# A change to a kernel

A Trainium2 kernel in Tile. Each change is traced through the code before it is run; then its result is given, and at the end why.

## The inputs

From the reference program:

~~~python
D_MODEL = 1024
BATCH = 1
SEQ = 512
DEPTH = 2
N_EVEN = (DEPTH + 1) // 2
N_ODD = DEPTH // 2
D_FF = 2816
POOL_WINDOWS = (2, 4, 8, 16)
POOL_GROUPS = len(POOL_WINDOWS)
POOL_DIM = D_MODEL // 2
POOL_GROUP_DIM = POOL_DIM // POOL_GROUPS
MLA_HEADS = 8
QK_NOPE_DIM = D_MODEL // 16
QK_ROPE_DIM = D_MODEL // 32
QK_HEAD_DIM = QK_NOPE_DIM + QK_ROPE_DIM
V_HEAD_DIM = D_MODEL // 16
Q_LORA_RANK = 3 * D_MODEL // 8
KV_LORA_RANK = D_MODEL // 4
ROPE_THETA = 10000.0
Q_BLOCK = 128
MIX_IN_EVEN = POOL_DIM + Q_LORA_RANK + KV_LORA_RANK + QK_ROPE_DIM
MIX_OUT_EVEN = POOL_DIM + MLA_HEADS * V_HEAD_DIM
CONV_DIM = D_MODEL
CONV_WIDTH = 3
NORM_EPS = 1e-6
kernel_name = "hybrid_pool_mla_shortconv_macaron"
_drawn_inputs = setup_inputs
def setup_inputs(seed: int = 0) -> dict:
    key = jax.random.key(seed)
    ks = iter(jax.random.split(key, 32))
    def dense(shape, fan_in):
        return jax.random.normal(next(ks), shape, jnp.float32) * (fan_in ** -0.5)
    def gain(shape):
        return 1.0 + 0.05 * jax.random.normal(next(ks), shape, jnp.float32)
    return {
        "x": jax.random.normal(next(ks), (BATCH, SEQ, D_MODEL), jnp.float32),
        "ffn1_norm": gain((DEPTH, D_MODEL)),
        "ffn1_w_gate": dense((DEPTH, D_MODEL, D_FF), D_MODEL),
        "ffn1_w_up": dense((DEPTH, D_MODEL, D_FF), D_MODEL),
        "ffn1_w_down": dense((DEPTH, D_FF, D_MODEL), D_FF),
        "mix_norm": gain((DEPTH, D_MODEL)),
        "ffn2_norm": gain((DEPTH, D_MODEL)),
        "ffn2_w_gate": dense((DEPTH, D_MODEL, D_FF), D_MODEL),
        "ffn2_w_up": dense((DEPTH, D_MODEL, D_FF), D_MODEL),
        "ffn2_w_down": dense((DEPTH, D_FF, D_MODEL), D_FF),
        "a_w_in": dense((N_EVEN, D_MODEL, MIX_IN_EVEN), D_MODEL),
        "a_q_a_norm": gain((N_EVEN, Q_LORA_RANK)),
        "a_w_q_up": dense((N_EVEN, Q_LORA_RANK, MLA_HEADS * QK_HEAD_DIM), Q_LORA_RANK),
        "a_kv_a_norm": gain((N_EVEN, KV_LORA_RANK)),
        "a_w_kv_up": dense((N_EVEN, KV_LORA_RANK, MLA_HEADS * (QK_NOPE_DIM + V_HEAD_DIM)), KV_LORA_RANK),
        "a_q_head_norm": gain((N_EVEN, QK_HEAD_DIM)),
        "a_k_head_norm": gain((N_EVEN, QK_HEAD_DIM)),
        "a_w_pool": dense((N_EVEN, POOL_GROUPS, POOL_GROUP_DIM, POOL_GROUP_DIM), POOL_GROUP_DIM),
        "a_pool_scale": gain((N_EVEN, POOL_DIM)),
        "a_w_out": dense((N_EVEN, MIX_OUT_EVEN, D_MODEL), MIX_OUT_EVEN),
        "c_w_in": dense((N_ODD, D_MODEL, 3 * CONV_DIM), D_MODEL),
        "c_conv_w": dense((N_ODD, CONV_WIDTH, CONV_DIM), CONV_WIDTH),
        "c_w_out": dense((N_ODD, CONV_DIM, D_MODEL), CONV_DIM),
    }
def setup_inputs(seed=0):
    import zlib
    import numpy as np
    out = dict(_drawn_inputs(seed))
    spreads = {}
    factors = {'a_q_a_norm': 8.0,
     'a_kv_a_norm': 5.918,
     'a_q_head_norm': 8.0,
     'a_k_head_norm': 8.0,
     'ffn2_norm': 7.751,
     'a_pool_scale': 7.855}
    for name, (base, spread) in spreads.items():
        noise = np.random.default_rng([zlib.crc32(name.encode()), seed]).standard_normal(out[name].shape)
        drawn = base * np.exp(spread * noise) if base else spread * noise
        out[name] = __import__('jax').numpy.asarray(drawn.astype(out[name].dtype))
    for name, factor in factors.items():
        out[name] = (out[name] * factor).astype(out[name].dtype)
    return out
~~~

## The kernel

This version passes the check below. Parts that the changes do not touch are left out, as marked.

~~~python
from contextlib import ExitStack
import numpy as np
import concourse.bass as bass
import concourse.tile as tile
from concourse import mybir
from concourse._compat import with_exitstack
from concourse.masks import make_identity
F32 = mybir.dt.float32
F32R = mybir.dt.float32r
AF = mybir.ActivationFunctionType
ALU = mybir.AluOpType
AX = mybir.AxisListType
P = 128
D = 1024
T = 512
FF = 2816
NK = D // P
NF = FF // P
NT = T // P
EPS = 1e-6
H = 8
DN = 64
DR = 32
DQK = DN + DR
DV = 64
QL = 384
KVL = 256
WINDOWS = (2, 4, 8, 16)
SCALE = DQK ** -0.5
CH = 1024
MASKED = -3.0e38
@with_exitstack
def trunk(ctx: ExitStack, tc: tile.TileContext, a, out):
    nc = tc.nc
    const = ctx.enter_context(tc.tile_pool(name="const", bufs=1))
    xp = ctx.enter_context(tc.tile_pool(name="xp", bufs=1))
    wp = ctx.enter_context(tc.tile_pool(name="wp", bufs=4))
    tp = ctx.enter_context(tc.tile_pool(name="tp", bufs=2))
    sp = ctx.enter_context(tc.tile_pool(name="sp", bufs=3))
    pp = ctx.enter_context(tc.tile_pool(name="pp", bufs=6, space=bass.MemoryType.PSUM))
    def bank(tag="bank", bufs=None):
        return pp.tile([P, 512], F32, tag=tag, name=tag, bufs=bufs)
    def held():
        return bank("held", 2)
    x = [xp.tile([P, T], F32, tag=f"x{k}", name=f"x{k}") for k in range(NK)]
    gains = const.tile([P, 6, NK], F32, name="gains")
    nc.scalar.dma_start(out=gains, in_=a["gains"])
    ones = const.tile([P, 2], F32, name="ones")
    nc.vector.memset(ones, 1.0)
    eps = const.tile([P, 1], F32, name="eps")
    nc.vector.memset(eps, EPS)
    ident = const.tile([P, P], F32, name="ident")
    make_identity(nc, ident)
    chunks = []
    for l in range(2):
        for f in ("ffn1", "ffn2"):
            if f == "ffn2":
                if l == 0:
                    chunks += [(a["a_lat"][j], CH) for j in range(5)]
                    chunks += [(a["a_kr"], NK * DR)]
                    chunks += [(a["a_u"][j], CH) for j in reversed(range(4))]
                    chunks += [(a["a_w_out"][j, :, :CH // 2], CH // 2) for j in range(NK)]
                    chunks += [(a["a_w_out"][j, :, CH // 2:], CH // 2) for j in range(NK)]
                else:
                    for j in range(NK):
                        chunks += [(a["c_w_in"][s * NK + j], CH) for s in (1, 2, 0)]
                    chunks += [(a["c_w_out"][j], CH) for j in range(NK)]
            for j in range(NF):
                chunks += [(a[f + "_w_gate"][l, j], CH), (a[f + "_w_up"][l, j], CH)]
            for m in range(NK):
                for k0 in range(0, NF, NK):
                    n = min(NK, NF - k0) * P
                    chunks += [(a[f + "_w_down"][l, m, :, k0 * P:k0 * P + n], n)]
    ready = []
    used = [0]
    def split(raw, hi, lo):
        nc.scalar.copy(hi, raw)
        nc.vector.tensor_sub(lo, raw, hi.bitcast(F32))
    def weights(ahead=3):
        i = used[0]
        used[0] += 1
        while len(ready) < min(i + ahead, len(chunks)):
            src, n = chunks[len(ready)]
            raw = wp.tile([P, CH], F32, tag="raw", name="raw", bufs=2)
            nc.sync.dma_start(out=raw[:, :n], in_=src)
            hi = wp.tile([P, CH], F32R, tag="whi", name="whi")
            lo = wp.tile([P, CH], F32R, tag="wlo", name="wlo")
            split(raw[:, :n], hi[:, :n], lo[:, :n])
            ready.append((hi, lo))
        return ready[i]
    def mm3(ps, wh, wl, ah, al, start, stop):
        nc.tensor.matmul(ps, wh, ah, start=start, stop=False)
        nc.tensor.matmul(ps, wh, al, start=False, stop=False)
        nc.tensor.matmul(ps, wl, ah, start=False, stop=stop)
    def column(ps, w, act, first=True, last=True):
        wh, wl = w
        for k, (ah, al) in enumerate(act):
            s = slice(k * P, (k + 1) * P)
            mm3(ps, wh[:, s], wl[:, s], ah, al, first and k == 0, last and k == len(act) - 1)
    xs = [None] * NK
    class Norm:
        acc = None
    def scaled(k, which):
        g = gains[:, which, k:k + 1]
        xh = xp.tile([P, T], F32R, tag=f"xh{k}", name=f"xh{k}")
        xl = xp.tile([P, T], F32R, tag=f"xl{k}", name=f"xl{k}")
        nc.scalar.activation(xh, x[k], AF.Copy, scale=g)
        nc.vector.scalar_tensor_tensor(xl, x[k], g, xh.bitcast(F32), ALU.mult, ALU.subtract)
        xs[k] = (xh, xl)
    def squares(k):
        sq = tp.tile([P, T], F32, tag="sq", name="sq")
        nc.scalar.activation(sq, x[k], AF.Square)
        if k == 0:
            Norm.acc = tp.tile([P, T], F32, tag="acc", name="acc", bufs=1)
            nc.gpsimd.tensor_copy(Norm.acc, sq)
        else:
            nc.gpsimd.tensor_add(Norm.acc, Norm.acc, sq)
    def norm_in(k, which):
        scaled(k, which)
        squares(k)
    def begin():
        half = CH // 2
        pair = []
        for i in range(2):
            src, n = chunks[i]
            pair.append((src, wp.tile([P, CH], F32, tag="raw", name="raw", bufs=2),
                         wp.tile([P, CH], F32R, tag="whi", name="whi"),
                         wp.tile([P, CH], F32R, tag="wlo", name="wlo")))
            ready.append(pair[-1][2:])
        def w(i, e):
            c = slice(e * half, (e + 1) * half)
            src, raw, hi, lo = pair[i]
            nc.sync.dma_start(out=raw[:, c], in_=src[:, c])
            return lambda: split(raw[:, c], hi[:, c], lo[:, c])
        def load(k):
            nc.sync.dma_start(out=x[k], in_=a["x"][k])
            return lambda: scaled(k, 0)
        idle = tp.tile([P, T], mybir.dt.bfloat16, tag="sq", name="idle")
        nc.vector.memset(idle, 0.0)
        warm = held()
        for _ in range(10):
            nc.tensor.matmul(warm, idle[:, :P], idle, start=True, stop=True)
        for f in [w(0, 0), load(0), load(1), w(1, 0), load(2), load(3), w(0, 1), load(4), w(1, 1),
                  load(5), load(6), load(7)]:
            f()
        g, u = bank(), bank()
        (gh, gl), (uh, ul) = weights(), weights()
        for k in range(NK):
            s = slice(k * P, (k + 1) * P)
            mm3(g, gh[:, s], gl[:, s], *xs[k], k == 0, k == NK - 1)
            mm3(u, uh[:, s], ul[:, s], *xs[k], k == 0, k == NK - 1)
        return g, u
    def rsqrt(v, n, tag):
        s = sp.tile([P, n], F32, tag=tag + "s", name="s")
        nc.scalar.activation(s, v, AF.Sqrt)
        r0 = sp.tile([P, n], F32, tag=tag + "r", name="r0")
        nc.vector.reciprocal(r0, s)
        c = sp.tile([P, n], F32, tag=tag + "c", name="c")
        nc.vector.tensor_mul(c, r0, r0)
        nc.vector.tensor_mul(c, c, v)
        nc.vector.tensor_scalar(c, c, -0.5, 1.5, ALU.mult, ALU.add)
        r = sp.tile([P, n], F32, tag=tag, name="r")
        nc.vector.tensor_mul(r, r0, c)
        return r
    def token_sums(ps, acc):
        for i in range(NT):
            nc.tensor.matmul(ps[:, 2 * i:2 * i + 2], acc[:, i * P:(i + 1) * P], ones,
                             start=True, stop=True)
    def norm_columns():
        ps = held()
        token_sums(ps, Norm.acc)
        v = sp.tile([P, NT], F32, tag="nv", name="nv")
        nc.vector.tensor_scalar(v, ps[:, 0:2 * NT:2], 1.0 / D, EPS, ALU.mult, ALU.add)
        return rsqrt(v, NT, "n")
    def norm_rows(r):
        rb = tp.tile([P, NT, P], F32, tag="rb", name="rb", bufs=1)
        nc.vector.tensor_copy(rb, r.unsqueeze(2).broadcast_to([P, NT, P]))
        ps = held()
        for i in range(NT):
            nc.tensor.matmul(ps[:, i * P:(i + 1) * P], rb[:, i, :], ident, start=True, stop=True)
        R = tp.tile([P, T], F32, tag="R", name="R", bufs=1)
        nc.scalar.copy(R, ps)
        return R
    def ffn(after, first=None):
        with tc.tile_pool(name="hp", bufs=1) as hp:
            R = None
            hs = []
            def product():
                ps = bank()
                column(ps, weights(), xs)
                return ps
            def pair():
                return product(), product()
            pairs = [first() if first else pair()]
            if first:
                pairs.append(pair())
                for k in range(NK):
                    squares(k)
                g = product()
                r = norm_columns()
            else:
                r = norm_columns()
                g = product()
            R = norm_rows(r)
            Rh = tp.tile([P, T], F32, tag="Rh", name="Rh", bufs=1)
            nc.scalar.mul(Rh, R, 0.5)
            pairs.append((g, product()))
            for j in range(NF):
                if len(pairs) < NF and j:
                    pairs.append(pair())
                g, u = pairs[j]
                t = tp.tile([P, T], F32, tag="t", name="t")
                nc.vector.tensor_mul(t, g, R)
                nc.scalar.activation(t, t, AF.Silu)
                hf = tp.tile([P, T], F32, tag="hf", name="hf")
                nc.vector.tensor_mul(hf, u, t)
                hh = hp.tile([P, T], F32R, tag=f"hh{j}", name=f"hh{j}")
                hl = hp.tile([P, T], F32R, tag=f"hl{j}", name=f"hl{j}")
                split(hf, hh, hl)
                hs.append((hh, hl))
            for m in range(NK):
                y = bank()
                for k0 in range(0, NF, NK):
                    k1 = min(NF, k0 + NK)
                    column(y, weights(), hs[k0:k1], k0 == 0, k1 == NF)
                if after is store and m == NK - 1:
                    halves(m, y, Rh)
                    break
                t = tp.tile([P, T], F32, tag="t", name="t")
                nc.vector.tensor_mul(t, y, Rh)
                nc.vector.tensor_add(x[m], x[m], t)
                after(m)
    def store(m):
        nc.sync.dma_start(out=out[m], in_=x[m])
    def halves(m, y, Rh):
        for e, eng in enumerate((nc.sync, nc.scalar)):
            c = slice(e * T // 2, (e + 1) * T // 2)
            t = tp.tile([P, T // 2], F32, tag="t", name="t")
            nc.vector.tensor_mul(t, y[:, c], Rh[:, c])
            nc.vector.tensor_add(x[m][:, c], x[m][:, c], t)
            eng.dma_start(out=out[m, :, c], in_=x[m][:, c])
    def even_mixer(after):
        with ExitStack() as es:
            mp = es.enter_context(tc.tile_pool(name="mp", bufs=1))
            def one(shape, name, dt=F32):
                return mp.tile(shape, dt, tag=name, name=name)
# ... lines 247 to 263 left out
            with tc.tile_pool(name="ap", bufs=1) as ap:
                def apt(shape, name, dt=F32):
                    return ap.tile(shape, dt, tag=name, name=name)
# ... lines 267 to 270 left out
                CS = apt([P, 2, 2, NT, DR], "CS")
# ... lines 272 to 277 left out
                for j in range(5):
                    n = H * DQK if j < 3 else H * (DN + DV)
                    raw = wp.tile([P, CH], F32, tag="raw", name="raw", bufs=2)
                    nc.sync.dma_start(out=raw[:, :n], in_=a["a_w_q_up"][j] if j < 3 else a["a_w_kv_up"][j - 3])
                    z = bank()
                    column(z, weights(), xs)
                    hi = ap.tile([P, n], F32R, tag=f"uph{j}", name=f"uph{j}")
                    lo = ap.tile([P, n], F32R, tag=f"upl{j}", name=f"upl{j}")
# ... lines 286 to 289 left out
                    if j == 1:
                        R = norm_rows(r)
                    zh = ap.tile([P, T], F32R, tag=f"zh{j}", name=f"zh{j}")
                    zl = ap.tile([P, T], F32R, tag=f"zl{j}", name=f"zl{j}")
# ... lines 294 to 297 left out
                    if j in (0, 3):
                        acc = (tp if j == 0 else ap).tile([P, T], F32, tag="acc", name="lacc", bufs=1)
                        nc.scalar.activation(acc, z, AF.Square)
                        accs.append(acc)
                    else:
                        sq = tp.tile([P, T], F32, tag="sq", name="sq")
# ... lines 304 to 317 left out
                for i in range(NT):
                    sq = tp.tile([P, T], F32, tag="sq", name="sq")
# ... lines 320 to 323 left out
                def rotate(eng, dst, src, w, shape, cs):
                    ta = ap.tile([P, H * DR], F32, tag="ra", name="ra", bufs=2)[:, :shape[1] * DR]
                    tb = ap.tile([P, H * DR], F32, tag="rbt", name="rbt", bufs=2)[:, :shape[1] * DR]
# ... lines 327 to 339 left out
                r2 = sp.tile([P, NT], F32, tag="r2", name="r2")
                nc.vector.tensor_mul(r2, r, r)
                v = sp.tile([P, 2, NT], F32, tag="lv", name="lv")
# ... lines 343 to 351 left out
                for i in range(NT):
# ... lines 353 to 374 left out
                    m = sp.tile([P, 2, H], F32, tag="hm", name="hm")
                    for hf in range(2):
                        sq = tp.tile([P, T], F32, tag="sq", name="sq")
# ... lines 378 to 380 left out
                    sq = tp.tile([P, T], F32, tag="sq", name="sq")
# ... lines 382 to 387 left out
                    F = sp.tile([P, 2, H], F32, tag="hF", name="hF")
# ... lines 389 to 404 left out
            cp = es.enter_context(tc.tile_pool(name="cp", bufs=1))
            mix = []
            for j in range(8):
                mix.append((cp.tile([P, T], F32R, tag=f"mh{j}", name=f"mh{j}"),
                            cp.tile([P, T], F32R, tag=f"ml{j}", name=f"ml{j}")))
            probs = [[cp.tile([P, 2 * (b + 1), 256], F32R, tag=f"p{b}{e}", name=f"p{b}{e}") for e in "hl"]
# ... lines 411 to 414 left out
            raw = wp.tile([P, CH], F32, tag="raw", name="raw", bufs=2)
            nc.sync.dma_start(out=raw[:, :4 * P], in_=a["a_w_pool"])
            wph, wpl = (cp.tile([P, 4 * P], F32R, tag=f"wp{e}", name=f"wp{e}") for e in range(2))
            split(raw[:, :4 * P], wph, wpl)
            def pooling():
                pooled = {}
                later = []
                def mapped(gi):
                    z = bank()
                    s = slice(gi * P, (gi + 1) * P)
                    mm3(z, wph[:, s], wpl[:, s], *pooled.pop(gi), True, True)
                    g = pcol[:, gi:gi + 1]
                    nc.scalar.activation(mix[gi][0], z, AF.Copy, scale=g)
                    nc.vector.scalar_tensor_tensor(mix[gi][1], z, g, mix[gi][0].bitcast(F32),
                                                   ALU.mult, ALU.subtract)
                def window(z, win):
                    u = tp.tile([P, T], F32, tag="t", name="u")
# ... lines 432 to 434 left out
                    while step < win:
                        nxt = tp.tile([P, T], F32, tag="sq", name="pw")
                        nc.gpsimd.tensor_copy(nxt[:, :step], cur[:, :step])
                        nc.gpsimd.tensor_add(nxt[:, step:], cur[:, step:], cur[:, :T - step])
                        cur = nxt
                        step *= 2
                    e = win - 1
                    po = tp.tile([P, T], F32, tag="hf", name="po")
                    nc.gpsimd.tensor_mul(po[:, :e], cur[:, :e], rcnt[:, :e])
                    nc.gpsimd.tensor_sub(po[:, :e], po[:, :e], u[:, :e])
                    return u, cur, po, e
                def means(gi, u, cur, po, e):
                    nc.vector.scalar_tensor_tensor(po[:, e:], cur[:, e:], 1.0 / (e + 1), u[:, e:],
                                                   ALU.mult, ALU.subtract)
                    pooled[gi] = mix[6 + gi % 2]
                    split(po, *pooled[gi])
# ... lines 451 to 464 left out
                open_y = {}
                def part(m, k0):
                    if k0:
                        open_y[m] = bank(), weights()
                    y, w = open_y[m]
                    column(y, [v[:, k0 * P:(k0 + 2) * P] for v in w], mix[k0:k0 + 2], k0 == 2, k0 == 0)
                    if not k0:
                        nc.vector.tensor_add(x[m], x[m], y)
# ... lines 473 to 485 left out
            def heads_in(h):
                res = []
                for w, src in ((0, qn), (1, kn)):
# ... lines 489 to 491 left out
                    hi = cp.tile([DQK, T], F32R, tag=f"qh{w}", name=f"qh{w}", bufs=2)
                    lo = cp.tile([DQK, T], F32R, tag=f"ql{w}", name=f"ql{w}", bufs=2)
# ... lines 494 to 498 left out
            def scores(n):
# ... lines 500 to 513 left out
                nm = sp.tile([P, 1], F32, tag="nm", name="nm")
                nc.vector.reduce_max(nm, ps[:, :w], axis=AX.X, negate=True)
                p = cp.tile([P, T], F32, tag="p", name="p", bufs=3)
                sm = sp.tile([P, 1], F32, tag="sm", name="sm")
                nc.scalar.activation(p[:, :w], ps[:, :w], AF.Exp, bias=nm, accum_out=sm)
                return p, sm, w
            def normalise(p, sm, w):
                rs = sp.tile([P, 1], F32, tag="rs", name="rs")
                nc.vector.reciprocal(rs, sm)
                nc.vector.tensor_scalar(p[:, :w], p[:, :w], rs, None, ALU.mult)
            def turned(n, p, w):
                h, i = divmod(n, NT)
                nb = i + 1
                ps = bank()
                for kt in range(nb):
                    nc.tensor.transpose(ps[:, kt * P:(kt + 1) * P], p[:, kt * P:(kt + 1) * P], ident)
                hi, lo = probs[i // 2]
                c = slice((i % 2) * P, (i % 2 + 1) * P)
                src = ps[:, :w].rearrange("p (k q) -> p k q", q=P)
                nc.scalar.copy(hi[:, :nb, c], src)
                nc.vector.tensor_sub(lo[:, :nb, c], src, hi[:, :nb, c].bitcast(F32))
# ... lines 535 to 555 left out
            N = H * NT
# ... lines 557 to 577 left out
    def odd_mixer(after):
        with tc.tile_pool(name="op", bufs=1) as op:
            cw = op.tile([P, 3, NK], F32, tag="cw", name="cw")
            nc.scalar.dma_start(out=cw, in_=a["c_conv_w"])
            vs = []
            for j in range(NK):
                gc = bank()
                column(gc, weights(), xs)
                if j == 0:
                    r = norm_columns()
                hh = bank()
                column(hh, weights(), xs)
                if j == 0:
                    R = norm_rows(r)
                    R2 = tp.tile([P, T], F32, tag="Rh", name="R2", bufs=1)
                    nc.vector.tensor_mul(R2, R, R)
                gb = bank()
                column(gb, weights(), xs)
                u = tp.tile([P, T], F32, tag="t", name="u")
                nc.vector.tensor_mul(u, gc, R2)
                nc.vector.tensor_mul(u, hh, u)
                y = tp.tile([P, T], F32, tag="hf", name="y")
                nc.vector.tensor_scalar(y, u, cw[:, 2, j:j + 1], None, ALU.mult)
                for s in (1, 2):
                    nc.vector.scalar_tensor_tensor(y[:, s:], u[:, :T - s], cw[:, 2 - s, j:j + 1], y[:, s:],
                                                   ALU.mult, ALU.add)
                b = tp.tile([P, T], F32, tag="sq", name="b")
                nc.vector.tensor_mul(b, gb, R)
                nc.vector.tensor_mul(b, b, y)
                vh = op.tile([P, T], F32R, tag=f"vh{j}", name=f"vh{j}")
                vl = op.tile([P, T], F32R, tag=f"vl{j}", name=f"vl{j}")
                split(b, vh, vl)
                vs.append((vh, vl))
            for m in range(NK):
                y = bank()
                column(y, weights(), vs)
                nc.vector.tensor_add(x[m], x[m], y)
                after(m)
    ffn(lambda m: norm_in(m, 1), begin)
    even_mixer(lambda m: norm_in(m, 2))
    ffn(lambda m: norm_in(m, 3))
    ffn(lambda m: norm_in(m, 4))
    odd_mixer(lambda m: norm_in(m, 5))
    ffn(store)
def _layout(i):
    def blocks(w, axis_out):
        k, n = w.shape[-2:]
        lead = w.shape[:-2]
        w = w.reshape(*lead, k // P, P, n // P, P)
        d = len(lead)
        w = w.transpose(*range(d), d + 2, d + 1, d, d + 3)
        return np.ascontiguousarray(w.reshape(*lead, n // P, P, k))
    def cols(v):
        v = v.reshape(*v.shape[:-1], v.shape[-1] // P, P)
        return np.ascontiguousarray(np.moveaxis(v, -1, 0))
    o = {"x": np.ascontiguousarray(i["x"][0].T).reshape(NK, P, T)}
    f1, mx, f2 = i["ffn1_norm"], i["mix_norm"], i["ffn2_norm"]
    o["gains"] = cols(np.stack([f1[0], mx[0], f2[0], f1[1], mx[1], f2[1]]))
    for f in ("ffn1", "ffn2"):
        for n in ("gate", "up", "down"):
            o[f"{f}_w_{n}"] = blocks(i[f"{f}_w_{n}"], n)
    w = i["a_w_in"][0]
    o["a_u"] = blocks(w[:, :512], 0)
    o["a_lat"] = blocks(w[:, 512:512 + QL + KVL], 0)
    o["a_kr"] = np.ascontiguousarray(w[:, 512 + QL + KVL:].reshape(NK, P, DR).transpose(1, 0, 2)).reshape(P, NK * DR)
    o["a_w_q_up"] = i["a_w_q_up"][0].reshape(3, P, H * DQK)
    kv = i["a_w_kv_up"][0].reshape(2, P, H, 2, DN)
    o["a_w_kv_up"] = np.ascontiguousarray(kv.transpose(0, 1, 3, 2, 4)).reshape(2, P, H * (DN + DV))
    o["a_lat_gain"] = cols(np.concatenate([i["a_q_a_norm"][0], i["a_kv_a_norm"][0]]))
    qk = np.stack([i["a_q_head_norm"][0], i["a_k_head_norm"][0]])
    o["a_head_gain_nope"] = np.ascontiguousarray(qk[:, :DN].T)
    o["a_head_gain_rope"] = np.ascontiguousarray(qk[:, DN:])
    o["a_w_pool"] = np.ascontiguousarray(i["a_w_pool"][0].transpose(1, 0, 2)).reshape(P, 4 * P)
    o["a_pool_scale"] = cols(i["a_pool_scale"][0])
    o["a_w_out"] = blocks(i["a_w_out"][0], 0)
    o["c_w_in"] = blocks(i["c_w_in"][0], 0)
    o["c_w_out"] = blocks(i["c_w_out"][0], 0)
    o["c_conv_w"] = cols(i["c_conv_w"][0])
    inv = np.float32(10000.0) ** (-np.arange(0, DR, 2, dtype=np.float32) / np.float32(DR))
    ang = np.arange(T, dtype=np.float32)[:, None] * inv[None, :]
    cs = np.stack([np.cos(ang), np.sin(ang)]).astype(np.float32)
    cs = np.concatenate([cs, cs], axis=-1).reshape(2, NT, P, DR)
    o["rope"] = np.ascontiguousarray(cs.transpose(2, 0, 1, 3))
    o["rcnt"] = (1.0 / np.arange(1, 17)).astype(np.float32)
    return o
def kernel(**inputs):
# ... lines 664 to 667 left out
    for name, v in _layout({k: np.asarray(v) for k, v in inputs.items()}).items():
        arrays[f"in_{name}"] = v
        aps[name] = nc.dram_tensor(f"in_{name}", v.shape, mybir.dt.from_np(v.dtype), kind="ExternalInput").ap()
    out = nc.dram_tensor("out_0", (NK, P, T), F32, kind="ExternalOutput").ap()
# ... lines 672 to 677 left out
~~~

## The check

Each version is built for the chip and then run in the instruction-level simulator with its race detector on. The run must end, and the outputs must be finite and agree with the reference within bounds. A version can fail by a data race, a semaphore race, a deadlock, NaN or inf, wrong values, a read of memory that it has not written, or a refusal by the build. The simulator fills memory that was never written with NaN and refuses most reads of bytes that still belong to an earlier tile. Tile gives a tile its slot at its first write; tiles of one tag take their slots in the order in which the code first writes them, while other ready work may be reordered; a deadlock over slots is found when the kernel is built. The race detector takes semaphore waits and drains, with what follows from them, as order. Queue order serves between TensorE's matmuls and transposes, except in the row-tile case below; on another engine it does not order a compute instruction's write after an earlier compute instruction's read, whatever the distance. It also counts as data races, when nothing orders them, two engines on one PSUM bank and 32-partition quadrant, reads included; two matmuls from different row tiles of one tiling mode into one bank and quadrant; and two Pool instructions in which different Q7 cores both read or both write the same 16 partitions, the cores being counted from each operand's start partition. A wait on an engine's compute instruction covers its earlier compute instructions. Most reads of SBUF or PSUM bytes last written under another tensor's name are refused, padding included.

## Change 1, to the kernel above

~~~diff
--- before.py
+++ after.py
@@ -28,13 +28,17 @@
 WINDOWS = (2, 4, 8, 16)
 SCALE = DQK ** -0.5
 CH = 1024
+NP = NF // 2
+HT = T // 2
+GROUPS = ((0, 4), (4, 8), (8, 11))
 MASKED = -3.0e38
 @with_exitstack
 def trunk(ctx: ExitStack, tc: tile.TileContext, a, out):
     nc = tc.nc
     const = ctx.enter_context(tc.tile_pool(name="const", bufs=1))
     xp = ctx.enter_context(tc.tile_pool(name="xp", bufs=1))
-    wp = ctx.enter_context(tc.tile_pool(name="wp", bufs=4))
+    wp = ctx.enter_context(tc.tile_pool(name="wp", bufs=3))
+    hx = ctx.enter_context(tc.tile_pool(name="hx", bufs=16))
     tp = ctx.enter_context(tc.tile_pool(name="tp", bufs=2))
     sp = ctx.enter_context(tc.tile_pool(name="sp", bufs=3))
     pp = ctx.enter_context(tc.tile_pool(name="pp", bufs=6, space=bass.MemoryType.PSUM))
@@ -42,7 +46,8 @@
         return pp.tile([P, 512], F32, tag=tag, name=tag, bufs=bufs)
     def held():
         return bank("held", 2)
-    x = [xp.tile([P, T], F32, tag=f"x{k}", name=f"x{k}") for k in range(NK)]
+    xt = xp.tile([P, NK, T], F32, tag="x", name="x")
+    x = [xt[:, k] for k in range(NK)]
     gains = const.tile([P, 6, NK], F32, name="gains")
     nc.scalar.dma_start(out=gains, in_=a["gains"])
     ones = const.tile([P, 2], F32, name="ones")
@@ -51,42 +56,106 @@
     nc.vector.memset(eps, EPS)
     ident = const.tile([P, P], F32, name="ident")
     make_identity(nc, ident)
+    RAW = 4
+    sums = [None]
+    def split(raw, hi, lo):
+        nc.scalar.copy(hi, raw)
+        nc.vector.tensor_sub(lo, raw, hi.bitcast(F32))
+    def raw_tile(name="raw"):
+        return wp.tile([P, CH], F32, tag="raw", name=name, bufs=RAW)
+    class Chunk:
+        def __init__(self, src, n):
+            self.src, self.n = src, n
+        def load(self):
+            self.raw = raw_tile()
+            nc.sync.dma_start(out=self.raw[:, :self.n], in_=self.src)
+        def halves(self):
+            hi = wp.tile([P, CH], F32R, tag="whi", name="whi")
+            lo = wp.tile([P, CH], F32R, tag="wlo", name="wlo")
+            split(self.raw[:, :self.n], hi[:, :self.n], lo[:, :self.n])
+            return hi, lo
+    class Seven(Chunk):
+        def __init__(self, unit, step, srcs, n):
+            self.unit, self.step, self.srcs, self.n = unit, step, srcs, n
+        def get(self, q):
+            t = raw_tile(f"a{q}")
+            nc.sync.dma_start(out=t[:, :self.n], in_=self.srcs[q])
+            self.unit[q] = t[:, :self.n]
+        def load(self):
+            for q in {"P1": (0,), "P6": (2, 3), "P2": (1,)}.get(self.step, ()):
+                self.get(q)
+        def halves(self):
+            u, n = self.unit, self.n
+            if self.step == "P6":
+                u["s"] = sums[0].tile([P, CH], F32, tag="st", name="as", bufs=2)[:, :n]
+                nc.vector.tensor_add(u["s"], u[2], u[3])
+                u["t"] = sums[0].tile([P, CH], F32, tag="st", name="at", bufs=2)[:, :n]
+                nc.vector.tensor_add(u["t"], u[0], u["s"])
+            elif self.step == "P7":
+                nc.vector.tensor_add(u[2], u[0], u[2])
+            elif self.step == "P3":
+                nc.vector.tensor_add(u["t"], u[1], u["t"])
+            self.raw = u[{"P1": 0, "P5": "s", "P6": "t", "P2": 1, "P7": 2, "P3": "t", "P4": 3}[self.step]]
+            return super().halves()
+    def seven(srcs, n):
+        unit = {}
+        return {s: Seven(unit, s, srcs, n) for s in ("P1", "P6", "P5", "P7", "P2", "P3", "P4")}
+    def staggered(kinds, full):
+        order = [(0, "P1")]
+        for i, kind in enumerate(kinds):
+            order += [(i, s) for s in ("P6", "P5", "P7", "P2")]
+            tail = [(i, "P3"), (i, "P4")]
+            if i + 1 == len(kinds) or i == full:
+                order += tail + [(i + 1, "P1")] * (i + 1 < len(kinds))
+            else:
+                order += [(i + 1, "P1")] + tail
+        return order
     chunks = []
+    plans = {}
     for l in range(2):
         for f in ("ffn1", "ffn2"):
             if f == "ffn2":
                 if l == 0:
-                    chunks += [(a["a_lat"][j], CH) for j in range(5)]
-                    chunks += [(a["a_kr"], NK * DR)]
-                    chunks += [(a["a_u"][j], CH) for j in reversed(range(4))]
-                    chunks += [(a["a_w_out"][j, :, :CH // 2], CH // 2) for j in range(NK)]
-                    chunks += [(a["a_w_out"][j, :, CH // 2:], CH // 2) for j in range(NK)]
+                    chunks += [Chunk(a["a_lat"][j], CH) for j in range(5)]
+                    chunks += [Chunk(a["a_kr"], NK * DR)]
+                    chunks += [Chunk(a["a_u"][j], CH) for j in reversed(range(4))]
+                    chunks += [Chunk(a["a_w_out"][j, :, :CH // 2], CH // 2) for j in range(NK)]
+                    chunks += [Chunk(a["a_w_out"][j, :, CH // 2:], CH // 2) for j in range(NK)]
                 else:
                     for j in range(NK):
-                        chunks += [(a["c_w_in"][s * NK + j], CH) for s in (1, 2, 0)]
-                    chunks += [(a["c_w_out"][j], CH) for j in range(NK)]
-            for j in range(NF):
-                chunks += [(a[f + "_w_gate"][l, j], CH), (a[f + "_w_up"][l, j], CH)]
-            for m in range(NK):
-                for k0 in range(0, NF, NK):
-                    n = min(NK, NF - k0) * P
-                    chunks += [(a[f + "_w_down"][l, m, :, k0 * P:k0 * P + n], n)]
+                        chunks += [Chunk(a["c_w_in"][s * NK + j], CH) for s in (1, 2, 0)]
+                    chunks += [Chunk(a["c_w_out"][j], CH) for j in range(NK)]
+            gu = a[f + "_w_gu"][l]
+            chunks += [Chunk(gu[0, q], CH) for q in (0, 2, 1, 3)]
+            what = []
+            for gi, (p0, p1) in enumerate(GROUPS):
+                last = gi + 1 == len(GROUPS)
+                what += [("gu", p) for p in range(max(p0, 1), p1 + 1 - last) if ("gu", p) not in what]
+                what += [("down", (gi, e)) for e in range(2)]
+            units = []
+            for kind, p in what:
+                if kind == "gu":
+                    units.append(seven([gu[p, q] for q in range(4)], CH))
+                else:
+                    gi, e = p
+                    p0, p1 = GROUPS[gi]
+                    n = 2 * (p1 - p0) * P
+                    w = a[f"{f}_w_down{gi}"][l]
+                    units.append(seven([w[e, q] for q in range(4)], n))
+            order = staggered([k for k, _ in what], max(j for j, (k, _) in enumerate(what) if k == "gu"))
+            plans[l, f] = what, order
+            chunks += [units[i][s] for i, s in order]
     ready = []
+    loaded = [0]
     used = [0]
-    def split(raw, hi, lo):
-        nc.scalar.copy(hi, raw)
-        nc.vector.tensor_sub(lo, raw, hi.bitcast(F32))
-    def weights(ahead=3):
+    def weights(ahead=3, fetched=6):
         i = used[0]
         used[0] += 1
         while len(ready) < min(i + ahead, len(chunks)):
-            src, n = chunks[len(ready)]
-            raw = wp.tile([P, CH], F32, tag="raw", name="raw", bufs=2)
-            nc.sync.dma_start(out=raw[:, :n], in_=src)
-            hi = wp.tile([P, CH], F32R, tag="whi", name="whi")
-            lo = wp.tile([P, CH], F32R, tag="wlo", name="wlo")
-            split(raw[:, :n], hi[:, :n], lo[:, :n])
-            ready.append((hi, lo))
+            while loaded[0] < min(max(len(ready) + 1, i + fetched), len(chunks)):
+                chunks[loaded[0]].load()
+                loaded[0] += 1
+            ready.append(chunks[len(ready)].halves())
         return ready[i]
     def mm3(ps, wh, wl, ah, al, start, stop):
         nc.tensor.matmul(ps, wh, ah, start=start, stop=False)
@@ -102,8 +171,8 @@
         acc = None
     def scaled(k, which):
         g = gains[:, which, k:k + 1]
-        xh = xp.tile([P, T], F32R, tag=f"xh{k}", name=f"xh{k}")
-        xl = xp.tile([P, T], F32R, tag=f"xl{k}", name=f"xl{k}")
+        xh = hx.tile([P, T], F32R, tag="hx", name=f"xh{k}")
+        xl = hx.tile([P, T], F32R, tag="hx", name=f"xl{k}")
         nc.scalar.activation(xh, x[k], AF.Copy, scale=g)
         nc.vector.scalar_tensor_tensor(xl, x[k], g, xh.bitcast(F32), ALU.mult, ALU.subtract)
         xs[k] = (xh, xl)
@@ -120,18 +189,17 @@
         squares(k)
     def begin():
         half = CH // 2
-        pair = []
-        for i in range(2):
-            src, n = chunks[i]
-            pair.append((src, wp.tile([P, CH], F32, tag="raw", name="raw", bufs=2),
-                         wp.tile([P, CH], F32R, tag="whi", name="whi"),
-                         wp.tile([P, CH], F32R, tag="wlo", name="wlo")))
-            ready.append(pair[-1][2:])
-        def w(i, e):
-            c = slice(e * half, (e + 1) * half)
-            src, raw, hi, lo = pair[i]
-            nc.sync.dma_start(out=raw[:, c], in_=src[:, c])
-            return lambda: split(raw[:, c], hi[:, c], lo[:, c])
+        c = chunks[0]
+        raw = raw_tile()
+        hi = wp.tile([P, CH], F32R, tag="whi", name="whi")
+        lo = wp.tile([P, CH], F32R, tag="wlo", name="wlo")
+        ready.append((hi, lo))
+        loaded[0] = 1
+        def w(e):
+            src, r, h, o = (t.rearrange("p (s c) -> p s c", s=2)[:, :, e * half // 2:(e + 1) * half // 2]
+                            for t in (c.src, raw, hi, lo))
+            nc.sync.dma_start(out=r, in_=src)
+            return lambda: split(r, h, o)
         def load(k):
             nc.sync.dma_start(out=x[k], in_=a["x"][k])
             return lambda: scaled(k, 0)
@@ -140,16 +208,14 @@
         warm = held()
         for _ in range(10):
             nc.tensor.matmul(warm, idle[:, :P], idle, start=True, stop=True)
-        for f in [w(0, 0), load(0), load(1), w(1, 0), load(2), load(3), w(0, 1), load(4), w(1, 1),
-                  load(5), load(6), load(7)]:
+        for f in [w(0), load(0), load(1), w(1), load(2), load(3)]:
             f()
-        g, u = bank(), bank()
-        (gh, gl), (uh, ul) = weights(), weights()
-        for k in range(NK):
-            s = slice(k * P, (k + 1) * P)
-            mm3(g, gh[:, s], gl[:, s], *xs[k], k == 0, k == NK - 1)
-            mm3(u, uh[:, s], ul[:, s], *xs[k], k == 0, k == NK - 1)
-        return g, u
+        later = [load(k) for k in range(4, NK)]
+        for k in range(4):
+            squares(k)
+        for k, f in enumerate(later):
+            f()
+            squares(4 + k)
     def rsqrt(v, n, tag):
         s = sp.tile([P, n], F32, tag=tag + "s", name="s")
         nc.scalar.activation(s, v, AF.Sqrt)
@@ -181,64 +247,183 @@
         R = tp.tile([P, T], F32, tag="R", name="R", bufs=1)
         nc.scalar.copy(R, ps)
         return R
-    def ffn(after, first=None):
-        with tc.tile_pool(name="hp", bufs=1) as hp:
-            R = None
-            hs = []
-            def product():
-                ps = bank()
-                column(ps, weights(), xs)
-                return ps
-            def pair():
-                return product(), product()
-            pairs = [first() if first else pair()]
+    def ffn(l, f, which, after, first=False):
+        what, order = plans[l, f]
+        with ExitStack() as es:
+            fp = es.enter_context(tc.tile_pool(name="fp", bufs=1))
+            sums[0] = fp
+            fac = {b: fp.tile([P, 2, 4, HT], F32R, tag=f"f{b}", name=f"f{b}")
+                   for b in ("B11", "T1", "N2", "B21", "T3", "N22", "T4")}
+            right = {"P1": "B11", "P5": "T1", "P6": "N2", "P2": "B21", "P7": "T3", "P3": "N22", "P4": "T4"}
+            def four(name):
+                return fp.tile([P, 4, HT], F32, tag=name, name=name)
             if first:
-                pairs.append(pair())
-                for k in range(NK):
-                    squares(k)
-                g = product()
-                r = norm_columns()
-            else:
-                r = norm_columns()
-                g = product()
+                begin()
+            banks = [bank() for _ in range(4)]
+            def quarter(outs, k0, start, stop, cut=None):
+                hi, lo = weights()
+                for e, ps in enumerate(outs):
+                    for i in range(4):
+                        s = slice((4 * e + i) * P, (4 * e + i + 1) * P)
+                        mm3(ps, hi[:, s], lo[:, s], *xs[k0 + i], start and i == 0, stop and i == 3)
+            quarter(banks[0:2], 0, True, False)
+            quarter(banks[2:4], 0, True, False)
+            r = norm_columns()
             R = norm_rows(r)
-            Rh = tp.tile([P, T], F32, tag="Rh", name="Rh", bufs=1)
-            nc.scalar.mul(Rh, R, 0.5)
-            pairs.append((g, product()))
-            for j in range(NF):
-                if len(pairs) < NF and j:
-                    pairs.append(pair())
-                g, u = pairs[j]
+            with tc.tile_pool(name="np", bufs=1) as np_:
+                xn = [np_.tile([P, 4, T], F32, tag=f"xn{e}", name=f"xn{e}") for e in range(2)]
+                def normal(e):
+                    for i in range(4):
+                        k = 4 * e + i
+                        nc.vector.scalar_tensor_tensor(xn[e][:, i], x[k], gains[:, which, k:k + 1], R,
+                                                       ALU.mult, ALU.mult)
+                def factor(b, v, sign=1.0):
+                    hi, lo = fac[b][:, 0], fac[b][:, 1]
+                    if sign > 0:
+                        split(v, hi, lo)
+                    else:
+                        nc.scalar.mul(hi, v, -1.0)
+                        nc.vector.scalar_tensor_tensor(lo, v, -1.0, hi.bitcast(F32), ALU.mult, ALU.subtract)
+                normal(0)
+                b11, b12 = xn[0][:, :, :HT], xn[0][:, :, HT:]
+                b21, b22 = xn[1][:, :, :HT], xn[1][:, :, HT:]
+                factor("B11", b11)
+                t1 = four("hb")
+                nc.vector.tensor_sub(t1, b12, b11)
+                factor("T1", t1)
+                normal(1)
+                nc.vector.tensor_sub(t1, t1, b22)
+                factor("N2", t1)
+                factor("B21", b21)
+                t3 = four("ht")
+                nc.vector.tensor_sub(t3, b22, b12)
+                factor("T3", t3)
+                factor("N22", b22, -1.0)
+                t4 = four("hb")
+                nc.vector.scalar_tensor_tensor(t4, t1, -1.0, b21, ALU.mult, ALU.subtract)
+                factor("T4", t4)
+            quarter(banks[0:2], 4, False, True)
+            quarter(banks[2:4], 4, False, True)
+            hy = es.enter_context(tc.tile_pool(name="hy", bufs=19, reuse_waits="tile"))
+            hfac = {}
+            def slot(p, i, name):
+                pool = (hx if i >= 5 else hy, hx, hx, hy, hy)[p % 5]
+                return pool.tile([P, T], F32R, tag="hx" if pool is hx else "hy", name=name)
+            def pair_halves(p, i, src):
+                hi, lo = slot(p, i, "hh"), slot(p, i + 1, "hl")
+                h3, l3 = (t.rearrange("p (e t) -> p e t", t=HT) for t in (hi, lo))
+                split(src, h3, l3)
+                return [(hi[:, e * HT:(e + 1) * HT], lo[:, e * HT:(e + 1) * HT]) for e in range(2)]
+            def blocks(p, hb):
+                d = {}
+                d["B11"], d["B21"] = pair_halves(p, 0, hb[:, 0:2])
+                n22 = slot(p, 2, "hn")
+                split(hb[:, 3], n22[:, :HT], n22[:, HT:])
+                d["N22"] = n22[:, :HT], n22[:, HT:]
+                ht = four("ht")
+                nc.vector.tensor_sub(ht[:, 0], hb[:, 2], hb[:, 0])
+                nc.vector.tensor_add(ht[:, 1], ht[:, 0], hb[:, 3])
+                nc.vector.scalar_tensor_tensor(ht[:, 2], hb[:, 3], -1.0, hb[:, 2], ALU.mult, ALU.subtract)
+                nc.vector.scalar_tensor_tensor(ht[:, 3], ht[:, 1], -1.0, hb[:, 1], ALU.mult, ALU.subtract)
+                d["T1"], d["N2"] = pair_halves(p, 3, ht[:, 0:2])
+                d["T3"], d["T4"] = pair_halves(p, 5, ht[:, 2:4])
+                hfac[p] = d
+            hb = four("hb")
+            for e in range(2):
+                g, u = banks[2 * e:2 * e + 2]
                 t = tp.tile([P, T], F32, tag="t", name="t")
                 nc.vector.tensor_mul(t, g, R)
                 nc.scalar.activation(t, t, AF.Silu)
-                hf = tp.tile([P, T], F32, tag="hf", name="hf")
-                nc.vector.tensor_mul(hf, u, t)
-                hh = hp.tile([P, T], F32R, tag=f"hh{j}", name=f"hh{j}")
-                hl = hp.tile([P, T], F32R, tag=f"hl{j}", name=f"hl{j}")
-                split(hf, hh, hl)
-                hs.append((hh, hl))
-            for m in range(NK):
-                y = bank()
-                for k0 in range(0, NF, NK):
-                    k1 = min(NF, k0 + NK)
-                    column(y, weights(), hs[k0:k1], k0 == 0, k1 == NF)
-                if after is store and m == NK - 1:
-                    halves(m, y, Rh)
-                    break
-                t = tp.tile([P, T], F32, tag="t", name="t")
-                nc.vector.tensor_mul(t, y, Rh)
-                nc.vector.tensor_add(x[m], x[m], t)
-                after(m)
+                v = tp.tile([P, T], F32, tag="t", name="v")
+                nc.vector.tensor_mul(v, u, R)
+                if e == 0:
+                    nc.vector.tensor_mul(hb[:, 0:4:2], v.rearrange("p (e t) -> p e t", t=HT),
+                                         t.rearrange("p (e t) -> p e t", t=HT))
+                else:
+                    nc.vector.tensor_mul(hb[:, 1], v[:, :HT], t[:, :HT])
+                    nc.vector.scalar_tensor_tensor(hb[:, 3], v[:, HT:], -1.0, t[:, HT:], ALU.mult, ALU.mult)
+            blocks(0, hb)
+            live = {}
+            def product(ps, e, w, acts, fresh):
+                hi, lo = w
+                for k, (ah, al) in enumerate(acts):
+                    s = slice((e * len(acts) + k) * P, (e * len(acts) + k + 1) * P)
+                    o = ps[:, e * HT:(e + 1) * HT]
+                    last = e == 1 and k == len(acts) - 1
+                    for i, (w_, a_) in enumerate(((hi, ah), (hi, al), (lo, ah))):
+                        nc.tensor.matmul(o, w_[:, s], a_, start=fresh and e == 0 and k == 0 and i == 0,
+                                         stop=last and i == 2, skip_group_check=True)
+            def copied(ps, name):
+                c = fp.tile([P, T], F32, tag=name, name=name)
+                nc.scalar.copy(c, ps)
+                return c
+            def gated(c, h, sign=1.0):
+                nc.scalar.activation(c[:, :HT], c[:, :HT], AF.Silu)
+                if sign > 0:
+                    nc.vector.tensor_mul(h, c[:, HT:], c[:, :HT])
+                else:
+                    nc.vector.scalar_tensor_tensor(h, c[:, HT:], -1.0, c[:, :HT], ALU.mult, ALU.mult)
+            def summed(name="c"):
+                return tp.tile([P, T], F32, tag="t", name=name)
+            def gate_up(i, p, s):
+                u = live.setdefault(i, {})
+                if s == "P1":
+                    u["hb"] = four("hb")
+                if s in ("P1", "P5", "P2"):
+                    u[{"P1": "X", "P5": "Y", "P2": "Z"}[s]] = bank()
+                ps = u["Z" if s == "P2" else "Y" if s in ("P5", "P3") else "X"]
+                w = weights()
+                b = fac[right[s]]
+                for e in range(2):
+                    product(ps, e, w, [(b[:, 0, k], b[:, 1, k]) for k in range(4)], s in ("P1", "P5", "P2"))
+                hb = u["hb"]
+                if s == "P1":
+                    u["x1"] = copied(ps, "x1")
+                elif s == "P6":
+                    u["x2"] = copied(ps, "x2")
+                elif s == "P2":
+                    c = summed()
+                    nc.vector.tensor_add(c, u["Z"], u["x1"])
+                    gated(c, hb[:, 0])
+                elif s == "P7":
+                    x3 = copied(ps, "x3")
+                    c = summed()
+                    nc.vector.tensor_sub(c, u["Y"], x3)
+                    gated(c, hb[:, 3], -1.0)
+                elif s == "P3":
+                    c = summed()
+                    nc.vector.scalar_tensor_tensor(c, u["Y"], -1.0, u["x2"], ALU.mult, ALU.add)
+                    gated(c, hb[:, 2])
+                elif s == "P4":
+                    c = summed()
+                    nc.scalar.activation(c[:, :HT], u["X"][:, :HT], AF.Silu, scale=-1.0)
+                    nc.vector.scalar_tensor_tensor(hb[:, 1], u["X"][:, HT:], -1.0, c[:, :HT], ALU.mult, ALU.mult)
+                    blocks(p, hb)
+            def down(i, p, s):
+                gi, e0 = p
+                p0, p1 = GROUPS[gi]
+                u = live.setdefault(i, {})
+                if s in ("P1", "P5", "P2"):
+                    u[{"P1": "X", "P5": "Y", "P2": "Z"}[s]] = bank()
+                ps = u["Z" if s == "P2" else "Y" if s in ("P5", "P3") else "X"]
+                w = weights()
+                for e in range(2):
+                    product(ps, e, w, [hfac[q][right[s]] for q in range(p0, p1)], s in ("P1", "P5", "P2"))
+                o11, o12, o21, o22 = (xt[:, 4 * e0 + 2 * i2:4 * e0 + 2 * i2 + 2, j * HT:(j + 1) * HT]
+                                      for i2 in range(2) for j in range(2))
+                v = ps.rearrange("p (e t) -> p e t", t=HT)
+                def add(o, sign):
+                    nc.vector.scalar_tensor_tensor(o, v, 0.5 * sign, o, ALU.mult, ALU.add)
+                add({"P1": o11, "P2": o11, "P6": o12, "P3": o12, "P7": o22, "P5": o22, "P4": o21}[s],
+                    -1.0 if s in ("P7", "P3", "P4") else 1.0)
+                if gi == len(GROUPS) - 1 and s == "P4":
+                    for k in range(4 * e0, 4 * e0 + 4):
+                        after(k)
+            for i, s in order:
+                kind, p = what[i]
+                (gate_up if kind == "gu" else down)(i, p, s)
     def store(m):
-        nc.sync.dma_start(out=out[m], in_=x[m])
-    def halves(m, y, Rh):
-        for e, eng in enumerate((nc.sync, nc.scalar)):
-            c = slice(e * T // 2, (e + 1) * T // 2)
-            t = tp.tile([P, T // 2], F32, tag="t", name="t")
-            nc.vector.tensor_mul(t, y[:, c], Rh[:, c])
-            nc.vector.tensor_add(x[m][:, c], x[m][:, c], t)
-            eng.dma_start(out=out[m, :, c], in_=x[m][:, c])
+        (nc.sync if m % 2 else nc.scalar).dma_start(out=out[m], in_=x[m])
     def even_mixer(after):
         with ExitStack() as es:
             mp = es.enter_context(tc.tile_pool(name="mp", bufs=1))
@@ -277,7 +462,7 @@
                 lat, accs = [], []
                 for j in range(5):
                     n = H * DQK if j < 3 else H * (DN + DV)
-                    raw = wp.tile([P, CH], F32, tag="raw", name="raw", bufs=2)
+                    raw = raw_tile()
                     nc.sync.dma_start(out=raw[:, :n], in_=a["a_w_q_up"][j] if j < 3 else a["a_w_kv_up"][j - 3])
                     z = bank()
                     column(z, weights(), xs)
@@ -412,7 +597,7 @@
             for b in range(2):
                 for t in probs[b]:
                     nc.vector.memset(t[:, 2 * b + 1, 0:P].bitcast(F32), 0.0)
-            raw = wp.tile([P, CH], F32, tag="raw", name="raw", bufs=2)
+            raw = raw_tile()
             nc.sync.dma_start(out=raw[:, :4 * P], in_=a["a_w_pool"])
             wph, wpl = (cp.tile([P, 4 * P], F32R, tag=f"wp{e}", name=f"wp{e}") for e in range(2))
             split(raw[:, :4 * P], wph, wpl)
@@ -439,7 +624,7 @@
                         cur = nxt
                         step *= 2
                     e = win - 1
-                    po = tp.tile([P, T], F32, tag="hf", name="po")
+                    po = cp.tile([P, T], F32, tag="hf", name="po", bufs=2)
                     nc.gpsimd.tensor_mul(po[:, :e], cur[:, :e], rcnt[:, :e])
                     nc.gpsimd.tensor_sub(po[:, :e], po[:, :e], u[:, :e])
                     return u, cur, po, e
@@ -589,14 +774,14 @@
                 column(hh, weights(), xs)
                 if j == 0:
                     R = norm_rows(r)
-                    R2 = tp.tile([P, T], F32, tag="Rh", name="R2", bufs=1)
+                    R2 = op.tile([P, T], F32, tag="Rh", name="R2", bufs=1)
                     nc.vector.tensor_mul(R2, R, R)
                 gb = bank()
                 column(gb, weights(), xs)
                 u = tp.tile([P, T], F32, tag="t", name="u")
                 nc.vector.tensor_mul(u, gc, R2)
                 nc.vector.tensor_mul(u, hh, u)
-                y = tp.tile([P, T], F32, tag="hf", name="y")
+                y = op.tile([P, T], F32, tag="hf", name="y", bufs=2)
                 nc.vector.tensor_scalar(y, u, cw[:, 2, j:j + 1], None, ALU.mult)
                 for s in (1, 2):
                     nc.vector.scalar_tensor_tensor(y[:, s:], u[:, :T - s], cw[:, 2 - s, j:j + 1], y[:, s:],
@@ -613,12 +798,12 @@
                 column(y, weights(), vs)
                 nc.vector.tensor_add(x[m], x[m], y)
                 after(m)
-    ffn(lambda m: norm_in(m, 1), begin)
+    ffn(0, "ffn1", 0, lambda m: norm_in(m, 1), True)
     even_mixer(lambda m: norm_in(m, 2))
-    ffn(lambda m: norm_in(m, 3))
-    ffn(lambda m: norm_in(m, 4))
+    ffn(0, "ffn2", 2, lambda m: norm_in(m, 3))
+    ffn(1, "ffn1", 3, lambda m: norm_in(m, 4))
     odd_mixer(lambda m: norm_in(m, 5))
-    ffn(store)
+    ffn(1, "ffn2", 5, store)
 def _layout(i):
     def blocks(w, axis_out):
         k, n = w.shape[-2:]
@@ -634,8 +819,12 @@
     f1, mx, f2 = i["ffn1_norm"], i["mix_norm"], i["ffn2_norm"]
     o["gains"] = cols(np.stack([f1[0], mx[0], f2[0], f1[1], mx[1], f2[1]]))
     for f in ("ffn1", "ffn2"):
-        for n in ("gate", "up", "down"):
-            o[f"{f}_w_{n}"] = blocks(i[f"{f}_w_{n}"], n)
+        gu = np.stack([i[f"{f}_w_gate"], i[f"{f}_w_up"]], 1).reshape(2, 2, 2, 4, P, 2, NP, P)
+        o[f"{f}_w_gu"] = np.ascontiguousarray(gu.transpose(0, 6, 5, 2, 4, 1, 3, 7)).reshape(2, NP, 4, P, CH)
+        d = i[f"{f}_w_down"].reshape(2, 2, NP, P, 2, 2, 2, P)
+        for gi, (p0, p1) in enumerate(GROUPS):
+            w = np.ascontiguousarray(d[:, :, p0:p1].transpose(0, 4, 5, 1, 3, 6, 2, 7))
+            o[f"{f}_w_down{gi}"] = w.reshape(2, 2, 4, P, 2 * (p1 - p0) * P)
     w = i["a_w_in"][0]
     o["a_u"] = blocks(w[:, :512], 0)
     o["a_lat"] = blocks(w[:, 512:512 + QL + KVL], 0)
~~~

### Trace

1. The hunks, in order.
- Constants `NP` = 11, `HT` = 256, `GROUPS`.
- `wp` bufs 4→3; new pool `hx`, 16 slots.
- `x` becomes eight views of one tile `xt`.
- `raw` bufs 2→4; `Chunk`, `Seven`, `staggered`; tag `st`, 2 slots, in `sums[0]`; `weights` loads 6 ahead, halves 3 ahead.
- `xh`, `xl` move to tag `hx`.
- `begin` loads one chunk in two strided halves; its matmuls move out.
- `ffn` rewritten as seven products: pools `fp`, `np`, `hy` (19, `reuse_waits="tile"`), banks X, Y, Z, `skip_group_check`; `halves` removed; `store` alternates queues.
- Mixers: `raw_tile()`; `po`, `R2`, `y` move to `cp`, `op`.
- Calls of `ffn`; `_layout` builds `w_gu`, `w_down{gi}`.

2. Chunk order. `what` = gu1–4, d00, d01, gu5–8, d10, d11, gu9, gu10, d20, d21; `full` = 13. Chunks 0–3 are plain, then 4 P1, 5 P6, 6 P5, 7 P7, 8 P2, 9 next P1, 10 P3, 11 P4, 12 next P6, period 7. The loop `for i, s in order` consumes them in the same order. Each `ffn` begins with four plain chunks, so halving ahead past an `ffn` end reaches no `Seven`, and `sums[0]` is current when P6 halves.

3. Does `raw` with 4 slots close a cycle? Call i halves chunk i+2 and loads up to i+5. Loads per unit: a0 (P1), a2, a3 (P6), a1 (P2). a0's last read is P7's add, a2's P7's split, a1's P3's add, a3's P4's split. Unit 0 holds all four. a0' waits for P7 halves (chunk 7), a2' for chunk 7, a3' for chunk 10, a1' (chunk 15) for chunk 11. Each tile is first read after the halves that free its slot: a3' at chunk 12, a1' at chunk 15. The halves depend on `whi`/`wlo` slots, freed by matmuls three chunks back. At the start, a0 takes chunk 0's slot after its split. No cycle appears. `even_mixer`'s raw at j=0 follows loads through lat2, with lat0 and lat1 halved. At j=1, live are lat3–lat5 (counting on from lat4, lat5 is `a_kr`) and raw0, four tiles for four slots. Call j=0 loads lat3–lat5 and halves lat2, while raw0 is split in lines 286–289, left out. Order: raw0, lat3, lat4, lat5 fill the slots after lat2 frees. Raw1 needs raw0 freed; lat6 needs lat3, halved in that call. Raw2 needs another: live are raw1, lat4, lat5, lat6, and raw1 frees in j=1. The ring holds if each raw is split within its trip, which the left-out lines decide.

4. `st`, 2 slots: s is last read at P5 halves, t at P3 halves (chunk 10); s', t' are written at chunk 12. Closed.

5. PSUM, tag `bank`, 6 slots. Four `banks` stay until the `hb` loop; gu1 takes X, Y, then Z after banks 0–1 are read. Steady state: X, Y, Z, X'. The first matmul of a fresh step has `start`; e=1 writes columns 256–511 without it. The Trainium skill, PSUM — Partial Sum Buffer, states that `first_mm` clears the bits of the whole bank on the written quadrants and that a matmul onto clear bits overwrites, so e=1 overwrites and later steps add. Hardware allows mid-group reads when synchronised, and Tile orders same-bank accesses of two engines. Each vector instruction takes one PSUM input.

6. `hx`, 16 slots, `hy`, 19. Seven tiles per p: p0 5 hy + 2 hx, p1, p2 7 hx, p3, p4 7 hy. p0–p4 are live together: hx 16, hy 19, exactly. The 16 `xs` tiles are last read in the final `quarter`, before `blocks(0)`. p5–p8 are written after d01 frees p0–p3: hx 2+7+7 = 16, hy 7(p4)+5+7 = 19. p9, p10 follow d11: hy 7(p8)+7+5 = 19, hx 2. Is gu10's P4 before d20? Index 13 is `full`, so its tail precedes the next P1. Is gu5's P1 before d01's tail harmful? It writes `hb`-tagged bytes only at P2. In the last group, `after(k)` at d20 P4 writes 8 `hx` tiles beside p10's 2; at d21 8 more, once p10 frees: its T3/T4 tile pair is last read by d21's P4 matmuls, which precede. 16 fit.

7. Tag `hb`, one slot. gu(p+1)'s `hb` is first written at its P7, after `blocks(p)` at P4. Its `tile()` call comes earlier, but the slot is taken at first write. `t1`, then `t4`, share tag `hb`. Lines: `t4 = four("hb")` and `scalar_tensor_tensor(t4, t1, -1.0, b21, ...)`. `four` allocates from `fp`, `bufs=1`, with `tag=name`, and passes no `bufs`. `t1` holds the one slot. `t4` needs a slot at its first write, which is this instruction; `t1` is released only after all its accessors, and this same instruction reads `t1`. The write waits for a release that waits for the write. No schedule breaks this; it occurs in the first `ffn`, and slot deadlocks are found at build.

8. SBUF, KiB per partition. xt 16; raw 16, whi/wlo 24; hx 32; tp: sq 4, acc 2, t 4, rb 2, R 2 = 14; fp: fac 7×8 = 56, hb 4, ht 4, st 8, x1–x3 6 = 78; hy 38; const under 1; sp small. Sum 16+40+32+14+78+38 = 218 plus const. The Trainium skill, SBUF — State Buffer, gives about 208 usable of 224. Check each term: `fac` is 2×4×256×4 B = 8192 B; `hy` 19×2048 = 38912 B; `hx` 32768 B. In bytes: 16384+16384+24576+32768+14336+79872+38912 = 223232, over about 212,800 by about 10,400, and under 229376. `np` (16) closes before `hy` opens: that phase totals 196. The passing code's `ffn` took near 16+32+8+32+20+88 = 196. So with the scratch reserved, `hy` or late `fp` tags do not fit.

9. Correction of step 8: `fac` recount 7×8192 = 57344; fp = 57344+4096+4096+8192+6144 = 79872, as used. `tp` left-out uses may add more. The total stands; whether the 16 KiB scratch is reserved for a kernel with no GpSimd DMA the Trainium skill does not say outright, nor do the printed lines show the limit or when it is tested. The keyword `reuse_waits` is also new and unconfirmed.

10. Values, briefly. X: P1, then +P6, +P7, +P4. `down` adds o12 = X2 − Y(P5+P3) correctly, but o22 = Y1 − X3 and o11 = P1 + P2 follow the same signs as `gate_up`; with N2 negated, X2 = P1 − P6, whose sign against o11 is doubtful. `Rh` is replaced by 0.5 with normalised inputs. Values come after any build fault.

11. Weighing. Two build-time faults: the `t1`/`t4` slot cycle, certain from printed lines, and a space total of 218 KiB against about 208, dependent on the limit in force. Pools appear to be sized when their tags are known, and a size check could precede scheduling; yet the limit is uncertain (224 would fit), whereas the cycle holds on every schedule and is met in program order before `hy` opens. The forecast is a deadlock found at build, with a space refusal second.

Verdict before the run: it deadlocks (chance of passing: 3 in 100).

### Result

The version deadlocked.

~~~text
DeadlockException: Deadlock detected!
Tile hb_317 (needed by I-318, InstTensorScalarPtr from kernel.py::303) is waiting for a slot of tag 'hb' (without tag= or offset=, a tile's tag is its name) of pool 'fp' (bufs=1); all of that tag's slots are held by hb_298.
Tile t_394 (needed by I-395, InstTensorTensor from kernel.py::335) is waiting for a slot of tag 't' (without tag= or offset=, a tile's tag is its name) of pool 'tp' (bufs=2); all of that tag's slots are held by t_388, v_391.
Tile x1_617 (needed by I-618, InstTensorCopy from kernel.py::358) is waiting for a slot of tag 'x1' (without tag= or offset=, a tile's tag is its name) of pool 'fp' (bufs=1); all of that tag's slots are held by x1_453.
Tile whi_659 (needed by I-661, InstTensorCopy from kernel.py::62) is waiting for a slot of tag 'whi' (without tag= or offset=, a tile's tag is its name) of pool 'wp' (bufs=3); all of that tag's slots are held by whi_555, whi_589, whi_625.
Tile a2_770 (needed by I-771, InstDMACopy from kernel.py::82) is waiting for a slot of tag 'raw' of pool 'wp' (bufs=4); all of that tag's slots are held by a0_657, a1_619, a2_515, a3_517.
If the tiles on a line above must be live at the same time, raise bufs= for their tag or give some of them another tag.
  line 861, in kernel: with tile.TileContext(nc) as tc:
~~~

## Trying a fix

Step 7 of the trace found this fault. In the message, `hb_298` is `t1` and `hb_317` is `t4`, needed by I-318, with tag `hb` of pool `fp` at bufs=1. A repair must write T4 without a second live slot; writing in place costs no space.

~~~diff
--- before.py
+++ after.py
@@ -300,7 +300,6 @@
                 factor("T3", t3)
                 factor("N22", b22, -1.0)
-                t4 = four("hb")
-                nc.vector.scalar_tensor_tensor(t4, t1, -1.0, b21, ALU.mult, ALU.subtract)
-                factor("T4", t4)
+                nc.vector.scalar_tensor_tensor(t1, t1, -1.0, b21, ALU.mult, ALU.subtract)
+                factor("T4", t1)
             quarter(banks[0:2], 4, False, True)
             quarter(banks[2:4], 4, False, True)
~~~

`t1` keeps its slot, the elementwise overwrite waits for the split of N2, and the slot frees before `hb` of pair 0 is written. The lines on `t`, `x1`, `whi` and `raw` follow from that stall, and their rings close when counted. The signs of the seven products agree. The main risk is space, about 218 KiB in `ffn` before the constants, which the patch does not raise; left-out lines of `even_mixer` are the second. Chance of passing: 70 in 100.

The patched version passed the check.

The run confirms that the slot cycle was the only fault in the way: the version builds, ends and agrees with the reference, so the space and the left-out lines of `even_mixer` that the forecast feared hold as well. The patch cures the fault and gives up no part of the change; the overwrite only waits for the split of N2 to read `t1`. The words "must write T4 without a second live slot" are too strong: the tag `ht` for `t4` would also break the cycle, since `t3` is last read before `t4` is written. That was not run. No other printed place needs mending. The patched version was not run on a chip.

## Why change 1 failed

The deciding rule is Tile's: a tile takes its slot at its first write, and the slot is free only after the holder's last access. The check's text gives the first half, and the message shows `hb_298` holding the tag's one slot. An instruction that reads the holder while first writing its successor in a one-slot tag can therefore never start. Before the change no tag `hb` existed; `ffn` formed no T factors, and its one-slot `hh{j}` and `hl{j}` each held one tile per call.

On a chip. The build stops while the instructions are being ordered, so no program exists and nothing reaches a chip.

The trace in hindsight. Step 7 decided it. False parts:
- Steps 8, 11: step 8 concludes, with the scratch reserved, that "`hy` or late `fp` tags do not fit", and step 11 counts the space as one of "Two build-time faults". The patched version takes no less space, and it builds, so the space was no fault.
- Step 3: "follows loads through lat2" and "Call j=0 loads lat3–lat5". The last `weights` call of the first `ffn` halves lat1 and loads through lat4, so lat2–lat4 and raw0 fill the four slots, and call j=0 loads one chunk alone, `a_kr`.
- Step 6: "It writes `hb`-tagged bytes only at P2." The first write is `hb[:, 3]` at P7, as step 7 says, and P2, P3 and P4 write the rest.
- Step 10: "with N2 negated, X2 = P1 − P6". `factor("N2", t1)` has the default sign; N2 is b12 − b11 − b22, `X` accumulates P1+P6, and o11 takes only P1 and P2, so the doubt has no ground. The patched version keeps these signs and agrees with the reference.

Step 3's mixer ring rested on left-out lines; the pass settles it, with the `hx` 16 and `hy` 19 counts of step 6.

To carry over. When a change reuses a tag that has one slot, check whether the first write of the new tile reads the tile that holds the slot, or must run before a remaining read of it; if so the build deadlocks on every schedule.
